# A change to a kernel

A Trainium2 kernel in raw Bass. Each change is traced through the code before it is run; then its result is given, and at the end why.

## The inputs

From the reference program:

~~~python
D_MODEL = 1024
BATCH = 1
SEQ = 1024
DEPTH = 2
GRID_W = 64
CTX_LEN = 256
D_MIX = 1024
HEAD_DIM = 64
EPS = 1e-6
A_GROUPS = 4
A_WIDTH = A_GROUPS * HEAD_DIM
CHUNK = 128
B_HEADS = 8
B_KV_HEADS = 2
B_GROUP = B_HEADS // B_KV_HEADS
B_WIDTH = B_HEADS * HEAD_DIM
B_KV_WIDTH = B_KV_HEADS * HEAD_DIM
Q_BLOCK = 128
ATTN_SCALE = HEAD_DIM ** -0.5
ROPE_THETA = 10000.0
HALF_ROT = HEAD_DIM // 2
ROPE_FREQS = HALF_ROT // 2
C_HEADS = 4
C_WIDTH = C_HEADS * HEAD_DIM
M_CHUNK = 128
F_BIAS_LO = 3.0
F_BIAS_HI = 6.0
SPLIT_SIZES = (A_WIDTH, A_WIDTH, A_WIDTH,
               B_WIDTH, B_KV_WIDTH, B_KV_WIDTH, B_WIDTH,
               C_WIDTH, C_WIDTH, C_WIDTH, C_WIDTH, C_WIDTH, 4 * C_HEADS)
D_IN = 3 * A_WIDTH + 2 * B_WIDTH + 2 * B_KV_WIDTH + 5 * C_WIDTH + 4 * C_HEADS
DEPTH_2 = 1
GLA_HEADS = 4
GLA_DK = 128
GLA_DV = 256
GLA_RANK = 16
GLA_TAU = 16.0
GLA_CHUNK = 64
GLA_QK = GLA_HEADS * GLA_DK
GLA_V = GLA_HEADS * GLA_DV
RET_HEADS = 4
RET_DK = 128
RET_DV = 256
def setup_inputs(seed=0):
    out = dict(first_inputs(seed))
    for name, value in second_inputs(seed + 1).items():
        if name != "x":
            out[name + "_2"] = value
    return out
def setup_inputs(seed=0):
    import zlib
    import numpy as np
    out = dict(_drawn_inputs(seed))
    spreads = {}
    factors = {'b_s': 8.0,
     'g_q': 8.0,
     'g_k': 8.0,
     'g_head': 5.52,
     'b_router_group_2': 3.547,
     'b_router_expert_2': 3.763}
    for name, (base, spread) in spreads.items():
        noise = np.random.default_rng([zlib.crc32(name.encode()), seed]).standard_normal(out[name].shape)
        drawn = base * np.exp(spread * noise) if base else spread * noise
        out[name] = __import__('jax').numpy.asarray(drawn.astype(out[name].dtype))
    for name, factor in factors.items():
        out[name] = (out[name] * factor).astype(out[name].dtype)
    return out
~~~

## The kernel

This version passes the check below. Parts that the changes do not touch are left out, as marked.

~~~python
from contextlib import ExitStack
import numpy as np
import concourse.bass as bass
from concourse import mybir
F32 = mybir.dt.float32
I32 = mybir.dt.int32
U32 = mybir.dt.uint32
ALU = mybir.AluOpType
ACT = mybir.ActivationFunctionType
AX = mybir.AxisListType.X
NC_T = 2
NL_T = 8
NT = NC_T + NL_T
T = NT * 128
ARENA = 53200
# ... lines 16 to 22 left out
class Signal:
    def __init__(self, sem, step):
        self.sem, self.step, self.n, self.at, self.counted = sem, step, 0, {}, False
    def by(self, *key):
        self.n += self.step
        assert self.at.setdefault(key, self.n) == self.n, key
        return self.sem, self.step
    def of(self, *key):
        return self.sem, (self.at[key] if self.counted else self.at.get(key, 1))
class Own:
    def __init__(self, sem):
        self.sem, self.n = sem, 0
# ... lines 35 to 56 left out
def mm(e, out, pairs):
    n = len(pairs)
    for i, (l, r) in enumerate(pairs):
        ins = e.matmul(out, l, r, start=(i == 0), stop=(i == n - 1))
    return ins
def turn(e, pairs, idn):
    for o, i in pairs:
        ins = e.transpose(o, i, idn)
    return ins
def tile(t):
    return slice(t * 128, (t + 1) * 128)
def half(g):
    return slice(g * 512, (g + 1) * 512)
class Arena:
    def __init__(self, arena):
        self.arena, self.at = arena, 0
# ... lines 73 to 82 left out
def lockstep(units):
    units = list(units)
    while units:
        units = [u for u in units if next(u, units) is not units]
def rounds(units):
    units = list(units)
    while units:
        units = [u for u in units if next(u, units) is not units]
        yield
def spread(work, blocks, gaps):
    for gap in gaps:
        for _ in range(gap):
            next(work, None)
        next(blocks, None)
    for _ in work:
        pass
# ... lines 99 to 106 stand in the diff
        for n in range(len(self.sets)):
            for i in (6, 2, 5, 7, 4):
                yield n, i
            if n + 1 < len(self.sets):
                yield n + 1, 1
            yield n, 3
def staggered(units):
    before = None
    for u in units:
        for x in (u, before, u, before):
            if x is not None:
                next(x, None)
        before = u
    next(before, None)
    next(before, None)
def program(nc, I, out):
    with ExitStack() as ctx:
        arena = ctx.enter_context(nc.sbuf_tensor("arena", [128, ARENA], F32))
# ... lines 125 to 142 left out
        P = [psum[:, i, :] for i in range(8)]
        def a_log1p(e, dst, src):
            ao.seq(e, e.activation(dst, src, ACT.Abs))
            ao.seq(e, e.activation(dst, dst, ACT.Exp, scale=-1.0))
            return e.activation(dst, dst, ACT.Ln, bias=1.0)
        def v_logsig(e, dst, x, log1p):
            return e.scalar_tensor_tensor(dst, x, 0.0, log1p, ALU.min, ALU.subtract)
# ... lines 150 to 159 left out
        al = Arena(arena)
        ident, ones, sel4, bsel, small = al(128), al(128), al(4, 128), al(128), al(64)
# ... lines 162 to 172 left out
        wseq = [("ada", 0, g) for g in range(4)]
        for l in range(DEPTH):
            wseq += [("in", l, g) for g in ((1, 0, 2, 5, 3) if l == 0 else (0, 1, 2, 3, 5))]
            wseq += [("ada",) + a for a in ada_later(l)]
            wseq += [("in", l, 4), ("in", l, 6), ("out", l, 0), ("out", l, 1)]
# ... lines 178 to 184 stand in the diff
        wat[("gg", 1)] = wat[("gg", 3)] = wat[("gg", 0)]
        def weight(name, cols):
            return wslot[wat[name]][:, 0:8 * cols].rearrange("p (k n) -> p k n", k=8)
        def load_w(e, name, src, cols, freed=None):
            if freed is not None:
                e.wait_ge(*freed)
            e.dma_start(weight(name, cols), src).then_inc(*w_in_[wat[name]].by(name))
        def w_ready(name):
            return w_in_[wat[name]].of(name)
        proj, turned, prod = signal("pe_projected"), signal("pe_turned"), signal("pe_multiplied")
        acop, aexp, arst = signal("a_copied"), signal("a_exponentials"), signal("a_rstd")
        vsta, vcop, vmul = signal("v_statistics"), signal("v_copied"), signal("v_products")
        gmul = signal("g_products")
# ... lines 198 to 213 left out
        wlr_in, ot_in = landed("lr_weights_landed"), landed("gated_landed")
        ot_out = [landed(f"gated_stored{i}") for i in range(2)]
        nm_in = [landed(f"gate_rows_landed{i}") for i in range(4)]
        part = signal("pe_block_products")
        bcop = signal("a_block_copied")
        bsum = signal("v_block_sums")
        xsum = signal("g_row_sums")
        wsum = signal("v_weight_sums")
        def pe_block(e, f, n, i):
            pair, wk, w, T = f.sets[n]
            x0, x1 = f.rows(pair)
            S, c = f.sums(pair), f.cols
            lo, hi, L, R = slice(0, 4), slice(4, 8), slice(0, c), slice(c, 2 * c)
            left, right, b = {1: (x0[:, lo], w[:, lo, L], 0), 2: (x0[:, hi], w[:, hi, L], 0),
                              3: (S[:, 3], w[:, hi, R], 2), 4: (x1[:, hi], T[:, 2], 3),
                              5: (S[:, 0], T[:, 0], 2), 6: (S[:, 1], T[:, 1], 1), 7: (S[:, 2], w[:, lo, R], 1)}[i]
            if i in (1, 4, 5, 6) and n == 0:
                f.first(e, i)
            if i == 1:
                e.wait_ge(*w_ready(wk))
                if n:
                    e.wait_ge(*bcop.of(f.key, n - 1, 11))
            elif i == 6:
                e.wait_ge(*wsum.of(wk, 2))
                e.wait_ge(*xsum.of(f.key, pair, 2))
                if n:
                    e.wait_ge(*bsum.of(f.key, n - 1, "u3"))
            elif i == 2:
                e.wait_ge(*bcop.of(f.key, n, 1))
            elif i == 5:
                e.wait_ge(*wsum.of(wk, 1))
                e.wait_ge(*xsum.of(f.key, pair, 1))
                if n:
                    e.wait_ge(*bsum.of(f.key, n - 1, 12))
            elif i == 7:
                e.wait_ge(*wsum.of(wk, 3))
                e.wait_ge(*xsum.of(f.key, pair, 3))
                e.wait_ge(*bsum.of(f.key, n, "u2"))
            elif i == 4:
                e.wait_ge(*wsum.of(wk, 4))
                if n:
                    e.wait_ge(*bsum.of(f.key, n - 1, 21))
            else:
                e.wait_ge(*xsum.of(f.key, pair, 4))
                e.wait_ge(*bsum.of(f.key, n, 22))
            for k in range(4):
                ins = e.matmul(P[f.banks[b]][:, 0:c], left[:, k, :], right[:, k, :], start=(k == 0 and i in (1, 4, 5, 6)),
                               stop=(k == 3), skip_group_check=(i in (2, 3, 7)))
            ins.then_inc(*part.by(f.key, n, i))
        def pe_blocks(e, f):
            for n, i in f.order():
                pe_block(e, f, n, i)
                yield
# ... lines 267 to 280 stand in the diff
                e.wait_ge(*part.of(f.key, n, 6))
                if n:
                    e.wait_ge(*bsum.of(f.key, n - 1, 12))
                e.tensor_tensor(u2, Yb, c1, ALU.add).then_inc(*bsum.by(f.key, n, "u2"))
                yield
                e.wait_ge(*part.of(f.key, n, 7))
                e.tensor_tensor(u3, Yb, c1, ALU.add).then_inc(*bsum.by(f.key, n, "u3"))
                yield
                e.wait_ge(*bsum.of(f.key, n, "u3"))
                e.tensor_tensor(f.dst(e, n, 22), Zb, u3, ALU.add).then_inc(*bsum.by(f.key, n, 22))
                yield
                e.wait_ge(*part.of(f.key, n, 4))
                e.tensor_tensor(f.dst(e, n, 21), Wb, u3, ALU.add).then_inc(*bsum.by(f.key, n, 21))
                yield
                e.wait_ge(*part.of(f.key, n, 3))
# ... lines 296 to 311 stand in the diff
                e.wait_ge(*plain)
            e.tensor_tensor(w[:, lo, R], w[:, hi, R], w[:, lo, R], ALU.subtract).then_inc(*wsum.by(wk, 3))
        def g_row_sums(e, f, pair, freed):
            x0, x1 = f.rows(pair)
            S, lo, hi = f.sums(pair), slice(0, 4), slice(4, 8)
            def free(i):
                if freed is not None:
                    e.wait_ge(*part.of(f.key, freed, i))
            free(5)
            e.tensor_tensor(S[:, 0], x1[:, lo], x1[:, hi], ALU.add).then_inc(*xsum.by(f.key, pair, 1))
            free(6)
            e.wait_ge(*xsum.of(f.key, pair, 1))
            e.tensor_tensor(S[:, 1], S[:, 0], x0[:, lo], ALU.subtract).then_inc(*xsum.by(f.key, pair, 2))
            free(7)
            e.tensor_tensor(S[:, 2], x0[:, lo], x1[:, lo], ALU.subtract).then_inc(*xsum.by(f.key, pair, 3))
            free(3)
            e.wait_ge(*xsum.of(f.key, pair, 2))
            e.tensor_tensor(S[:, 3], x0[:, hi], S[:, 1], ALU.subtract).then_inc(*xsum.by(f.key, pair, 4))
        def sp_setup(e):
            for n, (dst, src) in enumerate(((cvec[:, 0], I["c"]), (cvec[:, 1], I["c2"]), (ident, I["k_ident"]),
# ... lines 332 to 334 left out
                e.dma_start(dst, src).then_inc(*(cv_in if n < 2 else const_in).by(n))
# ... lines 336 to 397 left out
        def v_ada_mod(e, n, g, bank):
            dst = (MODs[0], MODs[1], MOD2)[n]
# ... lines 400 to 403 left out
        al.at = top
# ... lines 405 to 409 left out
        al.at = keep + 18212
        n_ss = al(NT)
        bc1, bu2, bu3 = al(256), al(256), al(256)
        al.at = keep + 9252
# ... lines 414 to 416 left out
        def rows(l, t):
            if l == 0:
                return I["ctx"][tile(t), :] if t < NC_T else I["x"][tile(t - NC_T), :]
            return X1[tile(t), :]
# ... lines 421 to 496 left out
        al.at = keep
# ... lines 498 to 511 left out
        def pe_gm_tile(e, l, t):
# ... lines 513 to 526 left out
            if full:
                if t == tiles_of(l)[0]:
                    e.wait_ge(*w_ready(("in", l, 0)))
# ... lines 530 to 538 left out
        def gm_blocks(l):
            def rows(p):
                return [xnT[:, :, tile(t)] for t in (2 * p, 2 * p + 1)]
            def sums(p):
                return bS
            def first(e, i):
                if i == 1:
                    for t in ((2, 3) if l == 0 else ()):
                        e.wait_ge(*acop.of("norm", 0, t))
                        e.wait_ge(*vcop.of("norm", 0, t))
                    e.wait_ge(*acop.of(*(("gmz", 0, 0) if l == 0 else ("kv", l, 0))))
                elif i == 6:
                    e.wait_ge(*acop.of(*(("gmz", 0, 1) if l == 0 else ("kv", l, 1))))
                elif l == 0:
                    e.wait_ge(*acop.of("gmx", 0, 0 if i == 5 else 1))
            def dst(e, n, q):
                t, j, g = 2 + 2 * (n // 2) + q // 10 - 1, q % 10 - 1, n % 2
                if g and j:
                    return KV[:, t, :]
                if t - 4 in tiles_of(l):
                    e.wait_ge(*vmul.of("gmy", l, t - 4))
# ... lines 560 to 566 stand in the diff
            f = gm_blocks(l)
            for t in ((0, 1) if l == 0 else (1,)):
                pe_gm_tile(e, l, t)
            stream = pe_blocks(e, f)
            next(stream)
            for p in range(1, NT // 2 + 1):
                if p < NT // 2:
                    for i in range(14):
                        next(stream, None)
                        if l == 0 and i in (0, 4) and 2 * p + 2 < NT:
                            pe_norm(e, 2 * p + 2 + i // 4)
                else:
                    e.wait_ge(*w_ready(("in", l, 2)))
                    for t in tiles_of(l)[0:2]:
                        e.wait_ge(*(bsum.of(f.key, gm_set(NT - 1, 1), "u3") if t % 2 else bcop.of(f.key, gm_set(NT - 1, 1), 11)))
                        pe_q(e, l, t)
                if p == 1:
                    e.wait_ge(*stage_in.of("gm", l))
                for t in gm_pair(l, p - 1):
# ... lines 586 to 592 left out
                    ins.then_inc(*prod.by("gm", l, t))
# ... lines 594 to 708 left out
            e.tensor_reduce(st[:, 4:8], q4, AX, ALU.add).then_inc(*vsta.by("gm", l, t))
# ... lines 710 to 730 left out
        def v_gm(e, l):
# ... lines 732 to 740 left out
            if l == 0:
# ... lines 742 to 749 left out
                sums = v_blocks(e, f, (0, 1))
            else:
                for _ in gates:
                    pass
                sums = v_blocks(e, f, (0, 1))
# ... lines 755 to 763 left out
            for p in range(1, NT // 2 + 1):
                if p > 1:
                    sums = v_blocks(e, f, (2 * p - 2, 2 * p - 1) if p < NT // 2 else ())
                spread(rounds([v_gm_tile(e, l, t) for t in gm_pair(l, p - 1)]), sums, BLOCK_GAPS)
        al.at = keep
# ... lines 769 to 780 left out
        def qk_parts(t, kind):
            n = 2 if kind == "k" else 8
            x_ = KV[:, t, 0:128] if kind == "k" else qs[:, t % 4, :]
            y_, z_, st = t1b[:, t % 2, 0:64 * n], t2b[:, t % 2, 0:64 * n], stb[:, t % 2, 0:n]
# ... lines 785 to 818 left out
        def a_qk(e, l):
            def norm(t, kind):
                n, x_, y_, z_, st = qk_parts(t, kind)
# ... lines 822 to 854 left out
        def g_qk(e, l):
            def part(t, kind):
                n, x_, y_, z_, st = qk_parts(t, kind)
# ... lines 858 to 879 left out
        def v_qk(e, l):
            e.wait_ge(*qk_in.of("qk", l))
            def part(t, kind):
                n, x_, y_, z_, st = qk_parts(t, kind)
# ... lines 884 to 956 left out
        al.at = mark
# ... lines 958 to 970 left out
        def sp_att(e, l):
            freed = [proj.of("q", l, NT - 1), proj.of("gate", l, NT - 1, 1), proj.of("gate", l, NT - 1, 1)]
# ... lines 973 to 1061 left out
        def v_att(e, l):
            units, last = att_units(l), None
            for u in range(len(units) + 3):
# ... lines 1065 to 1090 left out
                if x >= 0:
# ... lines 1092 to 1104 left out
                    last = vo.did(ins)
# ... lines 1106 to 1119 left out
                        e.wait_ge(*turned.of("P", l, u - 2, att_tiles(l, u - 2) // 2 - 1))
# ... lines 1121 to 1136 left out
        al.at = keep
# ... lines 1138 to 1148 left out
        al.at = chunk_end
# ... lines 1150 to 1155 left out
        al.at = top
# ... lines 1157 to 1371 left out
            turn(e, [(cols_bank(c), stack[:, tile(c)]) for c in range(NT)], ident).then_inc(*turned.by("cols", l))
# ... lines 1373 to 1839 left out
        def g_out(e, l):
            N = len(tiles_of(l))
# ... lines 1842 to 1849 left out
        al.at = top
        xnT_2 = al(8, T)
        mask_at = al.at - 1024
        lmask, AF = al(8, 128), al(8)
        work = al.at
        OT, Yc = al(8, 1024), al(8, 1024)
        ret_work = al.at
# ... lines 1857 to 1859 left out
        al.at = work
        BF, BB, VT, KT, QT = [0, 0], [0, 0], [0, 0], [0, 0], [0, 0]
# ... lines 1862 to 1884 left out
        raw_z = [Sb[:, 0, 2 * f:2 * f + 2, :].rearrange("p a b -> p (a b)") for f in range(4)] + [LRT[:, 512 * f:512 * f + 512] for f in range(2)]
# ... lines 1886 to 1892 left out
        def due(g, slots, after=0):
            return [(h, i) for h in range(4) for i, s in enumerate(slots) if SLOTS * h + s + after == g]
        def due_next(g, slots, after=0):
            first, later = slots
# ... lines 1897 to 2010 left out
        def a_gla_end(e, h, i):
            b_, order = BB[h % 2], back_order()
# ... lines 2013 to 2070 left out
                 ([(b[:, tile(0)], tmb[:, f % 2, 0:128])] if t >= NC_T else []), ident).then_inc(*turned.by("gla", h, f))
# ... lines 2072 to 2099 left out
        def v_gla_back(e, h, n):
            c, dst = back_order()[n], back_state(h, n + 1)
# ... lines 2102 to 2136 left out
        def v_gla_forth(e, h, c):
            dst = Sf[:, (c + 1) % 2, :]
# ... lines 2139 to 2234 left out
        def pe_gla_gg(e, h, i):
            c, part, wg = NC_T + i // 2, i % 2, weight(("gg", h), 256)
# ... lines 2237 to 2311 left out
        def a_gla_out(e, h, c):
            ts, i = tile(c - NC_T), c % 2
            e.wait_ge(*turned.of("gla_o", h, c))
            if h < 3:
                dst = ost[:, i, :].rearrange("p (j t) -> p j t", j=2)
                if h or c >= NC_T + 2:
                    e.wait_ge(*(ot_out[i].of(h, c - 2) if c >= NC_T + 2 else ot_out[i].of(h - 1, NT - 2 + i)))
            else:
                dst = OT[:, 6:8, ts]
# ... lines 2321 to 2422 left out
        def g_gla(e):
            for g in gla_slots():
# ... lines 2425 to 2428 left out
                    if s % 8:
                        g_gla_differences(e, h, s // 8, s % 8 - 1)
                for h, i in due(g, AT_GATE, 1):
# ... lines 2432 to 2553 stand in the diff
        Sbr, Sfr, ggr, accr = al(NL_T, 256), al(2, 256), al(2, 256), al(2, 128)
        gzr = sel4.rearrange("p (i a) b -> p i (a b)", i=2)
        lm = lmask.rearrange("p a b -> p (a b)")
        tmr = lm[:, 0:512].rearrange("p (a b) -> p a b", a=2)
        tz, ty = lm[:, 512:768], lm[:, 768:1024]
# ... lines 2559 to 2568 stand in the diff
            else:
                e.wait_ge(*vmul.of("ret_s", h - 1, NT - 1))
                e.wait_ge(*gmul.of("ret_q", h - 1, NT - 1))
            e.dma_start(rdm, I["k_rdm"][:, h, :]).then_inc(*stage_in.by("rdm", h))
            e.dma_start(rqd, I["k_rqd"][:, :, h, :]).then_inc(*stage_in.by("ret", h))
# ... lines 2574 to 2579 left out
        def pe_ret_in(e, h):
            w, order = weight(("ret", h), 512), back_order()
            e.wait_ge(*w_ready(("ret", h)))
            for p in range(NT + 1):
                if p < NT:
                    c0 = 0 if p >= NC_T else 128
                    if p >= 2:
                        e.wait_ge(*vcop.of("ret", h, p - 2))
                    mm(e, P[p % 2][:, c0:512], [(xnT_2[:, k, tile(order[p])], w[:, k, c0:512]) for k in range(8)]
                       ).then_inc(*proj.by("ret", h, p))
# ... lines 2590 to 2593 left out
                if p:
                    u = p - 1
                    lat, b = u >= NC_T, P[2 + u % 2]
                    e.wait_ge(*(vmul.of("ret_rope", h, u) if lat else acop.of("ret", h, u)))
# ... lines 2598 to 2608 left out
        def a_ret_in(e, h):
            order = back_order()
# ... lines 2611 to 2633 left out
        def v_ret_in(e, h):
            order = back_order()
# ... lines 2636 to 2640 left out
                    e.tensor_copy(Vr[:, order[p], :], P[i][:, 256:512]).then_inc(*vcop.by("ret", h, p))
# ... lines 2642 to 2656 left out
        def g_ret_in(e, h):
            order = back_order()
# ... lines 2659 to 2691 left out
        def v_ret_back(e, h, n):
            order = back_order()
# ... lines 2694 to 2723 left out
            mm(e, P[5][:, 0:256], [(xnT_2[:, k, tile(c)], wg[:, k, :]) for k in range(8)]).then_inc(*proj.by("rg", h, c))
# ... lines 2725 to 2838 left out
            for h in range(4):
                g_ret_in(e, h)
                g_ret_out(e, h)
# ... lines 2842 to 2858 stand in the diff
                e.wait_ge(*vmul.of("hn", t))
                e.dma_start(HN[tile(t), :], Yc[:, t, :]).then_inc(*hn_out[t].by(t))
        OB = [P[1:3], [P[0], P[3]]]
        def pe_out2(e):
            w = [weight(("out2", g), 512) for g in range(2)]
            for t in range(NL_T + 1):
                if t < NL_T:
                    for g in range(2):
# ... lines 2867 to 2884 stand in the diff
                    pe_logits(e, t - 2)
                if t >= 2:
# ... lines 2887 to 2898 left out
        def pe_logits(e, u):
# ... lines 2900 to 2905 left out
            for k in range(8):
                r = 64 * (k % 2)
                ins = e.matmul(P[6][r:r + 36, 0:128], wr[:, k, :], OT[:, k, tile(u)], start=(k < 2), stop=(k >= 6))
            ins.then_inc(*proj.by("logits", u))
        def pe_logits_turn(e, u):
            e.wait_ge(*vsta.of("foldl"))
            e.wait_ge(*acop.of("logits", u))
            if u:
# ... lines 2914 to 2921 stand in the diff
                    u = t - 1
                    e.wait_ge(*turned.of("hn", u, 0))
                    for j in range(4):
                        ins = e.activation(OT[:, j, tile(u)], P[4][:, tile(j)], ACT.Identity,
                                           bias=MOD2[:, 24 + j, 0:1], scale=AF[:, j:j + 1])
                    ins.then_inc(*acop.by("hn", u))
                if t < NL_T:
# ... lines 2929 to 2934 left out
                    a_inv_root(e, s_, 1024).then_inc(*arst.by("out2", t))
            a_logits(e, NL_T - 1)
        def a_logits(e, u):
# ... lines 2938 to 2942 left out
            for r in (0, 64):
                ins = e.activation(lgT[r:r + 36, :], P[6][r:r + 36, 0:128], ACT.Copy)
# ... lines 2945 to 2950 stand in the diff
                if t < NL_T:
                    for g in range(2):
                        e.wait_ge(*proj.of("out2", t, g))
                        e.tensor_tensor(XO[:, t, half(g)], OB[t % 2][g], gtr2[:, half(g)], ALU.mult
# ... lines 2955 to 2957 left out
                        e.tensor_tensor(XO[:, t, half(g)], XO[:, t, half(g)], xr2[:, t % 2, half(g)], ALU.add
# ... lines 2959 to 2968 left out
                if t < NL_T:
                    s_ = ss2[:, t:t + 1]
                    e.wait_ge(*arst.of("out2", t))
                    e.tensor_scalar(Yc[:, t, :], XO[:, t, :], s_, None, ALU.mult).then_inc(*vmul.by("hn", t))
# ... lines 2973 to 2976 left out
        def v_logits(e, u):
            e.wait_ge(*stage_in.of("route"))
            e.wait_ge(*turned.of("logits", u))
            e.tensor_tensor(LG[:, u, :], P[7][:, 36 * u:36 * u + 36], br, ALU.add).then_inc(*vmul.by("logits", u))
# ... lines 2981 to 3014 left out
        al.at = ret_work
        nx, fr, Xi, Fi, xst, rq, xe, vx, wf, zero, FX = [al(32) for _ in range(11)]
        pj, bs, gs, tmp, cb, cx = al(10, 16), al(2, 36), al(3, 32), al(16, 32), al(16, 15), al(32, 14)
        slT, cmp = al(128), al(32, 32)
        assert al.at <= ret_work + 4096
        al.at = ret_work + 4104
        wr, br, rev, tri, iota, tokid, tk, thr = al(8, 36), al(36), al(36), al(128), al(128), al(8), al(2, 8), al(16)
# ... lines 3022 to 3026 left out
        al.at = late + 512
        em, em2, OH, MS, lgT, foldl = al(8, 32), al(8, 32), al(2, 8, 32), al(8, 32), al(128), al(36)
        assert al.at <= ret_work + 8192
        al.at = ret_work
# ... lines 3031 to 3119 left out
        def v_route(e):
# ... lines 3121 to 3178 left out
            e.tensor_copy(ints[:, 0:64].rearrange("p (a b) -> p a b", a=2), gs[:, 0:2, :]).then_inc(*vsta.by("rows"))
# ... lines 3180 to 3191 left out
            e.tensor_copy(base.rearrange("p (a b) -> p a b", a=2)[:, :, 0:32], bs[:, :, 0:32]).then_inc(*vsta.by("base"))
        xb = [Yc[:, 2 + i, :].rearrange("p (k t) -> p k t", k=8) for i in range(2)]
        yo = [Yc[:, 4 + i, :] for i in range(2)]
# ... lines 3195 to 3201 stand in the diff
                    e.wait_ge(*xgu_in[(n - 1) % 2].of(n - 1))
                load_w(e, ("gu", n), I["w_gu"][tile(n), :].rearrange("p (k n) -> p k n", k=8), 512,
                       freed[n] if n < 3 else proj.of("up", n - 3))
                if n >= 4:
                    e.wait_ge(*prod.of("down", n - 4, 1))
                e.dma_start(arena[:, at_dn[n % 4]:at_dn[n % 4] + 2048], I["w_dn"][tile(n), :]).then_inc(*dn_in[n % 4].by(n))
# ... lines 3208 to 3517 left out
def second_inputs(r, x):
# ... lines 3519 to 3525 left out
    part = [np.arange(o[i], o[i + 1]) for i in range(12)]
    gq, gk, gv, gg, lf, lb, rq, rk, rv, rg, mg, mr = part
# ... lines 3528 to 3536 left out
    r["w_out2"] = _groups(x["w_out_2"][0], halves)
# ... lines 3538 to 3617 left out
def _inputs(x):
# ... lines 3619 to 3628 left out
    cols = [[av, au], [az, bk, bv], [bq], [bz], [ck, cv], [co, cz], [cq, cgp]]
    cols = [np.concatenate(c) for c in cols]
# ... lines 3631 to 3674 left out
~~~

## The check

Each version is built for the chip and then run in the instruction-level simulator with its race detector on. The run must end, and the outputs must be finite and agree with the reference within bounds. A version can fail by a data race, a semaphore race, a deadlock, NaN or inf, wrong values, a read of memory that it has not written, or a refusal by the build. The simulator fills memory that was never written with NaN and refuses most reads of bytes that still belong to an earlier tile.

## Change 1, to the kernel above

~~~diff
--- before.py
+++ after.py
@@ -99,8 +99,8 @@
     for _ in blocks:
         pass
 class Blocks:
-    def __init__(self, key, banks, cols, sets, rows, sums, first, dst):
-        self.key, self.banks, self.cols, self.sets = key, banks, cols, sets
+    def __init__(self, key, banks, cols, sets, rows, sums, first, dst, temps):
+        self.key, self.banks, self.cols, self.sets, self.temps = key, banks, cols, sets, temps
         self.rows, self.sums, self.first, self.dst = rows, sums, first, dst
     def order(self):
         yield 0, 1
@@ -178,7 +178,7 @@
         wseq += [("gla", 0), ("gla", 1), ("gg", 0), ("gla", 2), ("gla", 3), ("gg", 2)]
         wseq += [("bg", 0), ("bgm", 0), ("bg", 1), ("ret", 0), ("bgm", 1), ("rg", 0)]
         wseq += [(n, h) for h in range(1, 4) for n in ("ret", "rg")]
-        wseq += [(n, g) for g in range(2) for n in ("br", "brm")]
+        wseq += [("brm", 0), ("br", 0), ("br", 1), ("brm", 1)]
         wseq += [("out2", 0), ("out2", 1)]
         wseq += [("gu", n) for n in range(NB)]
         wat = {name: n % 3 for n, name in enumerate(wseq)}
@@ -267,14 +267,14 @@
         def a_block_first(e, f, n):
             e.wait_ge(*part.of(f.key, n, 1))
             if n:
-                e.wait_ge(*bsum.of(f.key, n - 1, "u3"))
-            e.activation(bc1[:, 0:f.cols], P[f.banks[0]][:, 0:f.cols], ACT.Copy).then_inc(*bcop.by(f.key, n, 1))
+                e.wait_ge(*bsum.of(f.key, n - 1, 21))
+            e.activation(f.temps[0], P[f.banks[0]][:, 0:f.cols], ACT.Copy).then_inc(*bcop.by(f.key, n, 1))
         def a_block_corner(e, f, n):
             e.wait_ge(*part.of(f.key, n, 2))
             e.activation(f.dst(e, n, 11), P[f.banks[0]][:, 0:f.cols], ACT.Copy).then_inc(*bcop.by(f.key, n, 11))
         def v_blocks(e, f, ns):
             c = f.cols
-            u2, u3, c1 = bu2[:, 0:c], bu3[:, 0:c], bc1[:, 0:c]
+            c1, u2, u3 = f.temps
             Yb, Zb, Wb = [P[b][:, 0:c] for b in f.banks[1:]]
             for n in ns:
                 e.wait_ge(*bcop.of(f.key, n, 1))
@@ -296,16 +296,22 @@
                 e.tensor_tensor(f.dst(e, n, 12), Zb, u2, ALU.add).then_inc(*bsum.by(f.key, n, 12))
                 yield
         BLOCK_GAPS = [0, 4, 0, 1, 2, 1, 4, 0, 1, 1]
-        def v_weight_sums(e, wk, w, T, plain):
+        def v_weight_sums(e, wk, w, T, plain, freed=None):
             c = w.shape[2] // 2
             lo, hi, L, R = slice(0, 4), slice(4, 8), slice(0, c), slice(c, 2 * c)
             e.wait_ge(*w_ready(wk))
+            if freed:
+                e.wait_ge(*part.of(*freed, 5))
             e.tensor_tensor(T[:, 0], w[:, lo, R], w[:, lo, L], ALU.subtract).then_inc(*wsum.by(wk, 1))
             yield
             e.wait_ge(*wsum.of(wk, 1))
+            if freed:
+                e.wait_ge(*part.of(*freed, 6))
             e.tensor_tensor(T[:, 1], w[:, hi, R], T[:, 0], ALU.subtract).then_inc(*wsum.by(wk, 2))
             yield
             e.wait_ge(*wsum.of(wk, 2))
+            if freed:
+                e.wait_ge(*part.of(*freed, 4))
             e.tensor_tensor(T[:, 2], w[:, hi, L], T[:, 1], ALU.subtract).then_inc(*wsum.by(wk, 4))
             yield
             if plain:
@@ -560,7 +566,7 @@
                     e.wait_ge(*prod.of("gm", l, t - 4))
                 return zb[:, t % 4, :] if g else vu[:, t % 4, 256 * j:256 * j + 256]
             sets = [(p, ("in", l, g), weight(("in", l, g), 512), bT[g]) for p in range(1, NT // 2) for g in range(2)]
-            return Blocks(("gm", l), (0, 1, 2, 3), 256, sets, rows, sums, first, dst)
+            return Blocks(("gm", l), (0, 1, 2, 3), 256, sets, rows, sums, first, dst, (bc1, bu2, bu3))
         def gm_freed(l, g):
             return part.of(("gm", l), gm_set(NT - 1, g), 3)
         def pe_gm(e, l):
@@ -2432,122 +2438,241 @@
                     g_gla_gate(e, h, NC_T + i)
                 for h, hf in due(g, AT_QF, 1):
                     g_gla_qf(e, h, hf)
+        gdg = lmask
+        lmf = lmask.rearrange("p a b -> p (a b)")
         al.at = ret_work
-        sg2 = al(2, 512)
+        sgg = al(2, 512)
+        zg6 = al(512)
+        al.at = ret_work + 3584
+        mTg, mSg = al(3, 4, 256), al(4, 4, 128)
+        gslot = raw_z + [zg6, arena[:, ret_work + 11320:ret_work + 11832]]
+        al.at = ret_work
+        rslot = [al(512) for _ in range(8)]
+        sgr, ctmp2 = al(2, 512), al(2, 512)
+        mTr, mSr = al(3, 4, 256), al(4, 4, 128)
+        mtr = al(2, 256)
+        assert al.at <= ARENA
+        gtr2 = arena[:, ret_work:ret_work + 1024]
+        MERGE = {"bg": [("bg", 0, 0), ("bgm", 1, 0), ("bg", 1, 0)],
+                 "br": [("brm", 0, 1), ("br", 0, 0), ("brm", 1, 0), ("br", 1, 0)]}
+        def merge_sets(name):
+            return [(w, g, p) for w, g, p0 in MERGE[name] for p in range(p0, 4)]
+        def merge_at(name, w, g, p):
+            return merge_sets(name).index((w, g, p))
+        def merge_slot(name, t):
+            return (gslot if name == "bg" else rslot)[t]
+        def merge_blocks(name):
+            every_set = merge_sets(name)
+            T, S = (mTg, mSg) if name == "bg" else (mTr, mSr)
+            def rows(n):
+                w, g, p = every_set[n]
+                return [xnT_2[:, :, tile(NC_T + t)] if w[-1] == "m" else OT[:, :, tile(t)] for t in (2 * p, 2 * p + 1)]
+            def sums(n):
+                return S
+            def first(e, i):
+                if name == "bg" and i == 1:
+                    e.wait_ge(*ot_in.of("gla"))
+            def dst(e, n, q):
+                w, g, p = every_set[n]
+                t, c = 2 * p + q // 10 - 1, 256 * (q % 10 - 1)
+                if w[-1] == "m":
+                    if g:
+                        e.wait_ge(*gmul.of("merge", name, 0, t))
+                    return merge_slot(name, t)[:, c:c + 256]
+                if name == "bg":
+                    return Yc[:, t, 512 * g + c:512 * g + c + 256]
+                if p or g:
+                    e.wait_ge(*vmul.of("merge", name, *((g, t - 2) if p else (g - 1, t + 6))))
+                return ctmp2[:, t % 2, c:c + 256]
+            sets = [(n, (w, g), weight((w, g), 512), T) for n, (w, g, p) in enumerate(every_set)]
+            temps = (lmf[:, 0:256], lmf[:, 256:512], lmf[:, 512:768]) if name == "bg" else (mtr[:, 0], mtr[:, 1], mtr[:, 0])
+            return Blocks(("merge", name), (0, 1, 2, 3), 256, sets, rows, sums, first, dst, temps)
+        def merge_freed(name, w, g):
+            return part.of(("merge", name), merge_at(name, w, g, 3), 3)
         def sp_merge(e, name):
             if name == "bg":
                 all_met(e, ("gla",))
                 load_w(e, ("bg", 1), I["w_bg"][1], 512, proj.of("gg", 3, NL_T - 1))
                 load_w(e, ("bgm", 1), I["w_bg_m"][1], 512, proj.of("merge_m", "bg", 0, 6))
                 return
-            load_w(e, ("br", 0), I["w_br"][0], 512, proj.of("rg", 2, NT - 1))
-            load_w(e, ("brm", 0), I["w_br_m"][0], 512, proj.of("ret", 3, NT - 1))
+            load_w(e, ("brm", 0), I["w_br_m"][0], 512, proj.of("rg", 2, NT - 1))
+            load_w(e, ("br", 0), I["w_br"][0], 512, proj.of("ret", 3, NT - 1))
             load_w(e, ("br", 1), I["w_br"][1], 512, proj.of("rg", 3, NT - 1))
-            load_w(e, ("brm", 1), I["w_br_m"][1], 512, proj.of("merge_b", "br", 0, 7))
-        ring = {"bg": 4, "br": 3}
-        gdg = lmask
-        def merge_free(e, name, n):
-            if n >= ring[name]:
-                e.wait_ge(*vmul.of("merge", name, n - ring[name]))
+            load_w(e, ("brm", 1), I["w_br_m"][1], 512, merge_freed("br", "brm", 0))
         def merge_m(e, name, g, t):
-            n, wm = 8 * g + t, weight((name + "m", g), 512)
+            wm = weight((name + "m", g), 512)
             if t == 0:
                 e.wait_ge(*w_ready((name + "m", g)))
-            merge_free(e, name, n)
-            mm(e, P[4 + n % ring[name]], [(xnT_2[:, k, tile(NC_T + t)], wm[:, k, :]) for k in range(8)]
+            mm(e, P[4 + t], [(xnT_2[:, k, tile(NC_T + t)], wm[:, k, :]) for k in range(8)]
                ).then_inc(*proj.by("merge_m", name, g, t))
-        def merge_b(e, name, g, t):
-            n, wb = 8 * g + t, weight((name, g), 512)
-            if t == 0:
-                e.wait_ge(*w_ready((name, g)))
-            merge_free(e, name, n)
-            mm(e, P[n % ring[name]], [(OT[:, k, tile(t)], wb[:, k, :]) for k in range(8)]
-               ).then_inc(*proj.by("merge_b", name, g, t))
+        def merge_gates(name, n):
+            every_set = merge_sets(name)
+            if name == "bg" and n < 4:
+                return 0, (2 * n, 2 * n + 1)
+            if name == "br" and n == 0:
+                return 0, (0, 1)
+            w, g, p = every_set[n - 1] if 0 < n <= len(every_set) else ("", 0, 0)
+            return (g, (2 * p, 2 * p + 1)) if w[-1:] == "m" else (0, ())
+        def merge_z(name, g, t):
+            if g == 0 and t in ((6, 7) if name == "bg" else (0, 1)):
+                return P[t if name == "bg" else 4 + t]
+            return merge_slot(name, t)
+        def merge_outs(name, n):
+            w, g, p = merge_sets(name)[n]
+            return (g, (2 * p, 2 * p + 1)) if w[-1] != "m" else (0, ())
         def pe_merge(e, name):
-            if name == "bg":
-                e.wait_ge(*ot_in.of("gla"))
-            for g in range(2):
-                for t in range(NL_T):
-                    turns = g and t >= 2 and name == "br"
-                    if turns and t == 2:
-                        pe_y2_turn(e, 0)
-                    if t >= 2 and (g or name == "br"):
-                        merge_m(e, name, g, t)
-                    if turns:
-                        pe_y2_turn(e, t - 1)
-                    merge_b(e, name, g, t)
-                    if g and t == 0 and name == "br":
-                        pe_gate_row2(e)
-                    if g and t == 1:
-                        merge_m(e, name, g, 0)
-                        merge_m(e, name, g, 1)
+            f = merge_blocks(name)
+            for n, i in f.order():
+                pe_block(e, f, n, i)
+                if name == "br" and i == 4 and n == merge_at("br", "br", 1, 1):
+                    pe_gate_row2(e)
+                if name == "br" and i in (5, 4) and n >= merge_at("br", "br", 1, 2):
+                    pe_y2_turn(e, 2 * (n - merge_at("br", "br", 1, 2)) + (i == 4))
+            if name == "br":
+                for t in (NL_T - 4, NL_T - 3):
+                    pe_y2_turn(e, t)
         def pe_gate_row2(e):
             e.wait_ge(*vsta.of("gate_row2"))
             for j in range(8):
-                ins = e.matmul(P[7 if j >= 4 else 3][:, tile(j % 4)], ones, gdg[:, j, :], start=True, stop=True)
+                ins = e.matmul(P[4 + j // 4][:, tile(j % 4)], ones, gdg[:, j, :], start=True, stop=True)
             ins.then_inc(*prod.by("gate_row2"))
         def pe_y2_turn(e, t):
-            e.wait_ge(*gmul.of("merge", "br", 8 + t))
+            e.wait_ge(*gmul.of("merge", "br", 1, t))
             for h in range(2):
                 if t:
                     e.wait_ge(*(vcop if h else acop).of("y2", t - 1))
-                else:
-                    e.wait_ge(*acop.of("gate_row2"))
-                turn(e, [(P[7 if h else 3][:, tile(j)], Yc[:, t, tile(4 * h + j)]) for j in range(4)], ident
+                turn(e, [(P[6 + h][:, tile(j)], Yc[:, t, tile(4 * h + j)]) for j in range(4)], ident
                      ).then_inc(*turned.by("y2", t, h))
         def a_y2(e, t):
             e.wait_ge(*turned.of("y2", t, 0))
-            e.activation(OT[:, 0:4, tile(t)], P[3].rearrange("p (j t) -> p j t", j=4), ACT.Copy).then_inc(*acop.by("y2", t))
+            e.activation(OT[:, 0:4, tile(t)], P[6].rearrange("p (j t) -> p j t", j=4), ACT.Copy).then_inc(*acop.by("y2", t))
         def v_y2(e, t):
             e.wait_ge(*turned.of("y2", t, 1))
             e.tensor_copy(OT[:, 4:8, tile(t)], P[7].rearrange("p (j t) -> p j t", j=4)).then_inc(*vcop.by("y2", t))
-        def merge_z(name, n):
-            return raw_z[n] if name == "bg" and n < 6 else P[4 + n % ring[name]]
         def a_merge(e, name):
-            for n in range(16):
-                g, t = n // 8, n % 8
-                turns = g and t >= 2 and name == "br"
-                if n == 8 and name == "br":
+            f, tmp = merge_blocks(name), sgg if name == "bg" else sgr
+            N, last = len(f.sets), merge_at(name, name, 1, 0)
+            a_block_first(e, f, 0)
+            for n in range(N):
+                g, ts = merge_gates(name, n)
+                if name == "bg" and n == 0:
+                    for t in ts:
+                        a_log1p(e, tmp[:, t % 2, :], merge_z(name, g, t)).then_inc(*aexp.by("merge", name, g, t))
+                a_block_corner(e, f, n)
+                if name == "br" and n > last + 1:
+                    a_y2(e, 2 * (n - last) - 4)
+                if name == "bg" and n == 0:
+                    for t in ts:
+                        a_merge_exp(e, name, g, t)
+                else:
+                    for t in ts:
+                        if n:
+                            for q in (11, 12) if t % 2 == 0 else (21, 22):
+                                if merge_z(name, g, t) is merge_slot(name, t) and (g or name == "br"):
+                                    e.wait_ge(*(bcop if q == 11 else bsum).of(f.key, n - 1, q))
+                        elif name == "br":
+                            e.wait_ge(*proj.of("merge_m", name, g, t))
+                        if t >= 2 or g:
+                            e.wait_ge(*vsta.of("merge", name, *((g, t - 2) if t >= 2 else (g - 1, t + 6))))
+                        a_log1p(e, tmp[:, t % 2, :], merge_z(name, g, t)).then_inc(*aexp.by("merge", name, g, t))
+                if n + 1 < N:
+                    a_block_first(e, f, n + 1)
+                if not (name == "bg" and n == 0):
+                    for t in ts:
+                        a_merge_exp(e, name, g, t)
+                if name == "br" and n == last + 2:
                     e.wait_ge(*prod.of("gate_row2"))
+                    for t in (0, 1):
+                        e.wait_ge(*gmul.of("merge", "br", 1, t))
                     for h in range(2):
-                        ins = e.activation(gtr2[:, half(h)], P[7 if h else 3], ACT.Copy)
+                        ins = e.activation(gtr2[:, half(h)], P[4 + h], ACT.Copy)
                     ins.then_inc(*acop.by("gate_row2"))
-                if turns and t == 2:
-                    a_y2(e, 0)
-                e.wait_ge(*proj.of("merge_m", name, g, t))
-                if n >= 2:
-                    e.wait_ge(*(vmul if name == "bg" else gmul).of("merge", name, n - 2))
-                a_log1p(e, sg2[:, t % 2, :], merge_z(name, n)).then_inc(*aexp.by("merge", name, n))
-                e.wait_ge(*vsta.of("merge", name, n))
-                e.activation(sg2[:, t % 2, :], sg2[:, t % 2, :], ACT.Exp).then_inc(*aexp.by("merges", name, n))
-                if turns:
-                    a_y2(e, t - 1)
+                if name == "br" and n > last + 1:
+                    a_y2(e, 2 * (n - last) - 3)
+            if name == "br":
+                for t in (NL_T - 4, NL_T - 3):
+                    a_y2(e, t)
+        def a_merge_exp(e, name, g, t):
+            z = merge_slot(name, t)
+            e.wait_ge(*vsta.of("merge", name, g, t))
+            e.activation(z, z, ACT.Exp).then_inc(*aexp.by("merges", name, g, t))
         def v_merge(e, name):
-            for n in range(16):
-                g, t = n // 8, n % 8
-                s = sg2[:, t % 2, :]
-                turns = g and t >= 2 and name == "br"
-                if n == 8 and name == "br":
+            f, tmp = merge_blocks(name), sgg if name == "bg" else sgr
+            T = mTg if name == "bg" else mTr
+            N, last = len(f.sets), merge_at(name, name, 1, 0)
+            def weights(n, after):
+                w, g, p = merge_sets(name)[n]
+                plain = proj.of("merge_m", "br", 0, 1) if w == "brm" and g == 0 else None
+                return v_weight_sums(e, (w, g), weight((w, g), 512), T, plain, after)
+            for _ in weights(0, None):
+                pass
+            for n in range(N):
+                g, ts = merge_gates(name, n)
+                new = weights(n + 1, (f.key, n)) if n + 1 < N and f.sets[n + 1][1] != f.sets[n][1] else iter(())
+                sums = v_blocks(e, f, (n,))
+                next(sums)
+                for t in ts:
+                    s = merge_slot(name, t)
+                    e.wait_ge(*aexp.of("merge", name, g, t))
+                    v_logsig(e, s, merge_z(name, g, t), tmp[:, t % 2, :]).then_inc(*vsta.by("merge", name, g, t))
+                if name == "br" and n == last:
                     for j in range(8):
                         ins = e.tensor_scalar(gdg[:, j, :], ident, MOD2[:, 16 + j, 0:1], None, ALU.mult)
                     ins.then_inc(*vsta.by("gate_row2"))
-                if turns and t == 2:
-                    v_y2(e, 0)
-                e.wait_ge(*aexp.of("merge", name, n))
-                v_logsig(e, s, merge_z(name, n), s).then_inc(*vsta.by("merge", name, n))
-                if turns:
-                    v_y2(e, t - 1)
-                e.wait_ge(*aexp.of("merges", name, n))
-                e.wait_ge(*proj.of("merge_b", name, g, t))
-                e.tensor_tensor(Yc[:, t, half(g)] if name == "bg" else s, P[n % ring[name]], s, ALU.mult
-                                ).then_inc(*vmul.by("merge", name, n))
+                next(sums)
+                if name == "br" and n > last + 1:
+                    v_y2(e, 2 * (n - last) - 4)
+                next(sums)
+                next(new, None)
+                next(new, None)
+                next(sums)
+                next(new, None)
+                for _ in sums:
+                    pass
+                for _ in new:
+                    pass
+                if name == "br" and n > last + 1:
+                    v_y2(e, 2 * (n - last) - 3)
+                g, ts = merge_outs(name, n)
+                for t in ts:
+                    if name == "bg" and g == 0:
+                        continue
+                    s = merge_slot(name, t)
+                    for q in (12,) if t % 2 == 0 else (21, 22):
+                        e.wait_ge(*bsum.of(f.key, n, q))
+                    if t % 2 == 0:
+                        e.wait_ge(*bcop.of(f.key, n, 11))
+                    e.wait_ge(*aexp.of("merges", name, g, t))
+                    y_ = Yc[:, t, half(g)]
+                    e.tensor_tensor(*((y_, y_, s) if name == "bg" else (s, ctmp2[:, t % 2, :], s)), ALU.mult
+                                    ).then_inc(*vmul.by("merge", name, g, t))
+            if name == "br":
+                for t in (NL_T - 4, NL_T - 3):
+                    v_y2(e, t)
         def g_merge(e, name):
-            for n in range(16):
-                g, t = n // 8, n % 8
-                if name == "br":
-                    y_ = Yc[:, t, half(g)]
-                    e.wait_ge(*vmul.of("merge", name, n))
-                    e.tensor_tensor(y_, y_, sg2[:, t % 2, :], ALU.add).then_inc(*gmul.by("merge", name, n))
+            f = merge_blocks(name)
+            N = len(f.sets)
+            def outs(n):
+                g, ts = merge_outs(name, n)
+                for t in ts:
+                    y_, s = Yc[:, t, half(g)], merge_slot(name, t)
+                    if name == "br":
+                        e.wait_ge(*vmul.of("merge", name, g, t))
+                        e.tensor_tensor(y_, y_, s, ALU.add).then_inc(*gmul.by("merge", name, g, t))
+                    elif g == 0:
+                        for q in (12,) if t % 2 == 0 else (21, 22):
+                            e.wait_ge(*bsum.of(f.key, n, q))
+                        if t % 2 == 0:
+                            e.wait_ge(*bcop.of(f.key, n, 11))
+                        e.wait_ge(*aexp.of("merges", name, g, t))
+                        e.tensor_tensor(y_, y_, s, ALU.mult).then_inc(*gmul.by("merge", name, g, t))
+            if name == "bg":
+                e.wait_ge(*ot_in.of("gla"))
+            for n in range(N):
+                g_row_sums(e, f, n, n - 1 if n else None)
+                if n:
+                    outs(n - 1)
+            outs(N - 1)
         al.at = ret_work
         Vr, KD, qTr, kTr = al(NT, 256), al(NT, 2, 128), al(NL_T * 128), al(T)
         rope2, rdm, rqd, rkd = al(2, 256), al(128), al(2, 128), small[:, 0:16]
@@ -2559,10 +2684,10 @@
         QFr, rst2 = rope2, small[:, 16:32]
         def sp_ret(e, h):
             load_w(e, ("ret", h), I["w_ret"][h], 512,
-                   (proj.of("merge_b", "bg", 0, 7), proj.of("ret", 0, NT - 1), proj.of("rg", 0, NT - 1),
+                   (merge_freed("bg", "bg", 0), proj.of("ret", 0, NT - 1), proj.of("rg", 0, NT - 1),
                     proj.of("rg", 1, NT - 1))[h])
             load_w(e, ("rg", h), I["w_rg"][h], 256,
-                   proj.of("merge_b", "bg", 1, 7) if h == 0 else proj.of("ret", h - 1, NT - 1))
+                   merge_freed("bg", "bg", 1) if h == 0 else proj.of("ret", h - 1, NT - 1))
             if h == 0:
                 all_met(e, ("merged", "bg"))
                 e.dma_start(rkd, I["k_rkd"]).then_inc(*stage_in.by("rkd"))
@@ -2842,17 +2967,18 @@
         al.at = ret_work
         al.at = ret_work + 1024
         xr2, sq2, ss2 = al(2, 1024), al(1024), al(NL_T)
-        gtr2 = arena[:, ret_work + 8192 + 2048:ret_work + 8192 + 3072]
         XO = xnT_2.rearrange("p k t -> p (k t)")[:, 0:8192].rearrange("p (t n) -> p t n", t=8)
         gtr3 = xnT_2.rearrange("p k t -> p (k t)")[:, 8192:9216]
         def sp_out2(e):
-            load_w(e, ("out2", 0), I["w_out2"][0], 512, proj.of("merge_m", "br", 0, 7))
-            load_w(e, ("out2", 1), I["w_out2"][1], 512, proj.of("merge_b", "br", 1, 7))
+            load_w(e, ("out2", 0), I["w_out2"][0], 512, merge_freed("br", "br", 0))
+            load_w(e, ("out2", 1), I["w_out2"][1], 512, merge_freed("br", "br", 1))
             e.wait_ge(*acop.of("gate_row2"))
             for t in range(NL_T):
                 if t == 2:
                     sp_route(e)
-                if t >= 2:
+                if t < 2:
+                    e.wait_ge(*gmul.of("merge", "br", 1, 5 + 2 * t))
+                else:
                     e.wait_ge(*vmul.of("out2x", t - 2, 1))
                 e.dma_start(xr2[:, t % 2, :], X2[tile(t), :]).then_inc(*rows_in[t % 2].by("res2", t))
             for t in range(NL_T):
@@ -2867,18 +2993,17 @@
                         if t >= 2:
                             e.wait_ge(*vmul.of("out2g", t - 2, g))
                         elif t:
-                            e.wait_ge(*acop.of("y2", NL_T - 1))
-                            e.wait_ge(*vcop.of("y2", NL_T - 1))
+                            e.wait_ge(*(bsum if g else bcop).of(("merge", "br"), len(merge_sets("br")) - 1, 21 if g else 11))
                         else:
                             e.wait_ge(*w_ready(("out2", g)))
-                            e.wait_ge(*vmul.of("merge", "br", 13 + g))
+                            e.wait_ge(*bsum.of(("merge", "br"), len(merge_sets("br")) - 1, 12 if g else "u3"))
                         if g == 0:
                             e.wait_ge(*acop.of("y2", t))
                             e.wait_ge(*vcop.of("y2", t))
                         mm(e, OB[t % 2][g], [(OT[:, k, tile(t)], w[g][:, k, :]) for k in range(8)]
                            ).then_inc(*proj.by("out2", t, g))
-                        if t == 0 and g == 0:
-                            pe_y2_turn(e, NL_T - 1)
+                        if t < 2 and g:
+                            pe_y2_turn(e, NL_T - 2 + t)
                         if g == 0 and t >= 2:
                             pe_logits(e, t - 2)
                 else:
@@ -2914,8 +3039,9 @@
                 e.wait_ge(*vmul.of("logits", u - 1))
             e.matmul(P[7][:, 36 * u:36 * u + 36], lgT, foldl, start=True, stop=True).then_inc(*turned.by("logits", u))
         def a_out2(e):
-            a_y2(e, NL_T - 1)
             for t in range(NL_T + 1):
+                if t < 2:
+                    a_y2(e, NL_T - 2 + t)
                 if t >= 2:
                     a_logits(e, t - 2)
                 if t:
@@ -2945,6 +3071,7 @@
             ins.then_inc(*acop.by("logits", u))
         def v_out2(e):
             e.tensor_tensor(foldl, ident[:, 0:36], ident[:, 64:100], ALU.add).then_inc(*vsta.by("foldl"))
+            v_y2(e, NL_T - 2)
             v_y2(e, NL_T - 1)
             e.wait_ge(*acop.of("gate_row2"))
             for t in range(NL_T + 1):
@@ -3195,7 +3322,7 @@
         hd = [Yc[:, 0, 256 * i:256 * i + 256] for i in range(2)]
         hT = [Yc[:, 0, 512 + 256 * i:768 + 256 * i].rearrange("p (f t) -> p f t", f=2) for i in range(2)]
         def sp_experts(e):
-            freed = [proj.of("merge_m", "br", 1, 7), proj.of("out2", 7, 0), proj.of("out2", 7, 1)]
+            freed = [merge_freed("br", "brm", 1), proj.of("out2", 7, 0), proj.of("out2", 7, 1)]
             e.wait_ge(*proj.of("logits", NL_T - 1))
             for n in range(NB):
                 if n >= 3:
~~~

### Trace

1. Hunks in order.
- `Blocks` gains `temps`.
- `wseq` puts `("brm", 0)` before `("br", 0)`.
- `a_block_first` waits `bsum` 21 in place of `"u3"` and writes `f.temps[0]`. `v_blocks` takes c1, u2, u3 from temps.
- `v_weight_sums` gains `freed`. gm passes `(bc1, bu2, bu3)`.
- The merges are rewritten as block products on P[0..3]. They use slot buffers, mT*/mS*, ctmp2, P[4..5] for br's z and gate_row2, P[6..7] for bg's z and for y2, and new keys on vmul, gmul, vsta and aexp.
- sp_ret, sp_out2 and sp_experts take new freed keys. gtr2 moves to ret_work.
- pe_out2, a_out2 and v_out2 now handle y2 tiles 6 and 7.

2. Do the weight slots still agree with the loads? Slots are n % 3. The tail is rg2, ret3, rg3, brm0, br0, br1, brm1, out2-0, out2-1, gu0.
- brm0 takes rg2's slot, and its load waits `proj.of("rg", 2, NT - 1)`. br0 takes ret3's and br1 takes rg3's, each with that wait.
- brm1 takes brm0's (`merge_freed("br", "brm", 0)`). out2-0 takes br0's, out2-1 takes br1's, and gu0 takes brm1's.
- For bg, ret0 takes bg0's slot and rg0 takes bg1's, with matching waits. All agree.

3. Does `mm(e, P[4 + t]` overrun eight banks? pe_merge no longer calls merge_m, so the remaining calls are in left-out lines. For bg, the old merge_m with n >= 4 waited `vmul.of("merge", name, n - 4)`. That is produced only after pe_merge, so calling it during gla would have hung. Tiles 4 to 7 of bg must therefore come from another routine. For br only tiles 0 and 1 are called ahead, in P[4] and P[5] as before.

4. br temps are `(mtr[:, 0], mtr[:, 1], mtr[:, 0])`, so c1 and u3 share bytes. Is c1 lost early? u2 reads c1, then u3 = Yb + c1 overwrites it in place. u3 waits `part` 7, and PE issues 7 only after `bsum.of(f.key, n, "u2")`, so u2 has completed. The next c1 write waits `bsum` n-1, 21. Vector emits 22 before 21, so both readers of u3 are finished. The u2 reuse waits 12 of n-1. The alias holds.

5. For gm the same change makes Scalar wait 21. That needs part(n-1, 4), which PE issues before (n, 1), so the block chain has no cycle. Whether a gm round between 22 and 21 waits on a later Scalar instruction depends on left-out lines of a_gm.

6. br sets: brm0 p1..3 are n 0..2, br0 is 3..6, brm1 is 7..10, br1 is 11..14, and last = 11.
- n=0: ACT does first(0), corner (part 2), log1p of t 0 and 1 from P[4] and P[5] after proj merge_m, first(1), then the exps. Vector does u2, logsig 0 and 1, u3, 22, 21, 12. first(1) needs only 21, which follows aexp already issued. PE (0,3) waits 22, and (1,1) waits bcop(0,11). Everything moves.
- n=3: gates for 6 and 7 wait bcop/bsum of n=2, and vmul for t 0 and 1 waits exps issued at n=0.
- n=7: corner waits `gmul` (br,0,0), issued by GpSimd in outs(3) after row sums 4. That is earlier, so there is no cycle.

7. ctmp2 has two slots. The write for t waits `vmul` (g, t-2), and for p=0, g=1 it waits (0, t+6). At n=11 those are t 6 and 7 of n=6, which are the last readers of those slots. This closes.

8. bg has 12 sets. n=0..3 gate g=0 from raw slots and P[6], P[7]. n=5..8 gate g=1 once 11/12 or 21/22 of n-1 landed. The slot overwrite in bgm1 waits `gmul` (bg,0,t), produced in outs(0..3) during n=1..4. The test `merge_z(...) is merge_slot(...)` compares the same list elements, so it is true for slots. GpSimd touches only Yc and the SBUF slots, never PSUM.

9. Weight sums for the next set: T0 waits part(n,5), T1 part(n,6), T2 part(n,4), the exact readers of T[0], T[1] and T[2]. Overwriting w[lo,R] waits `wsum` 2, after wsum 1 read it, and for brm0 also waits the plain merge_m of tile 1. PE 7 waits wsum 3, whose value comes after 4's. This closes.

10. gate_row2: PE writes P[4] and P[5] at n=12 after i=4, waiting `vsta` gate_row2. Vector increments that at n=11, after its g=0 logsigs, which waited on ACT's reads. ACT copies into gtr2 (rslot 0 and 1) at n=13 after gmul (1,0) and (1,1), the final users.

11. y2 turns: n=13 gives t 0 and 1, n=14 gives 2 and 3, after the loop 4 and 5, and pe_out2 does 6 and 7. Turn 1 waits vcop y2 0, which Vector does after u3 of n=13, and PE 7 precedes turn 1. Turn 2 needs gmul(1,2), from outs(12) after row sums 13. No cycle. OT tile t is overwritten only after set 11 + t//2 was read by PE, and GpSimd's row sums precede its gmul.

12. out2 banks: t=0 uses P[1] (waits u3) and P[2] (waits 12). t=1 uses P[0] (waits corner 11) and P[3] (waits 21). Each is that bank's last reader. Vector waits turn 7 before out2g(0); PE reaches turn 7 without needing out2g. ACT does a_y2(6) before any wait on out2x. logits(0) in P[6] comes when PE reaches t=2, beside a_y2(7) reading P[6]. ACT runs a_y2(7) ahead of hn 0; the wait in pe_logits is left out.

13. out2 overlays: xr2[0] is rslot 2 and 3, loaded after gmul(1,5). xr2[1] is rslot 4 and 5, after gmul(1,7). sp_route writes over ctmp2, mTr and mSr only after the gmul(1,7) wait, which follows every block. sq2 covers rslot 6 and 7, behind v_y2(7). This closes.

14. Start of br: Vector writes mTr and GpSimd writes mSr over the ret work area (kTr, Sbr) with only `w_ready` or no wait. Sbr's PE readers for head 3 must be finished. Whether the last ret instruction on Vector and GpSimd follows them is in left-out lines. bg's GpSimd has an explicit ot_in wait; br has none. OT reads for br0 (n=3) follow part(2,5), which depends on bcop and bsum issued after ACT's and Vector's ret work, so those are ordered.

15. Space: the br layout ends at ret_work + 11776, under the assert. gslot[7] ends 56 floats higher. The old ret layout ends near there, and ret_work itself cannot be formed.

16. Weighing: no printed line gives a certain fault. The riskiest new access with printed evidence is the c1/u3 alias, closed by PE 7's wait on `"u2"` and the wait on 21. The residual risk is a data race of mSr or mTr against the end of ret, then a hang in gm. The forecast is a pass.

Verdict before the run: it passes the check (chance of passing: 69 in 100).

### Result

The version passed the check. It also gave the right result on a Trainium2 chip.

## Why change 1 passed

A near version failed with a data race:

~~~text
RaceCondition: Single-core race (core 0)
WRITE(arena) without proper synchronization with prior op READ(arena) which is Pool instruction #905, but this WRITE is only synchronized with Pool instructions through #904. The current op is SDMA packets on HWDGE queue of SP (qSPDynamicHW) engines 0,1,2,3,4,5,6,7,8,9,10,11,12,13,14,15 (#276 on engine 0).
Prior Instruction I-34990 :  PL TensorTensor wait:S[v_products]>=888 out=[dt.float32@arena_set+37688:[[53200, 128], [1, 512]]] in=[dt.float32@arena_set+37688:[[53200, 128], [1, 512]], dt.float32@arena_set+43320:[[53200, 128], [1, 512]]] op=AluOpType.add  update:S[g_products]++1
[cut]
~~~

From that version to this one:

~~~diff
--- before.py
+++ after.py
@@ -2977,5 +2977,7 @@
                 if t == 2:
                     sp_route(e)
-                if t >= 2:
+                if t < 2:
+                    e.wait_ge(*gmul.of("merge", "br", 1, 5 + 2 * t))
+                else:
                     e.wait_ge(*vmul.of("out2x", t - 2, 1))
                 e.dma_start(xr2[:, t % 2, :], X2[tile(t), :]).then_inc(*rows_in[t % 2].by("res2", t))
~~~

The load into `xr2` was the most fragile place. `rslot` starts at `ret_work` and `xr2` at `ret_work + 1024`, so `xr2[:, 0]` covers slots 2 and 3, and `xr2[:, 1]` covers slots 4 and 5. The GpSimd adds still read those slots as the merge ends. `gmul.of("merge", "br", 1, 5 + 2 * t)` holds the loads until tiles 5 and 7 have been added.

The near version lacked only that wait. Its message shows an HWDGE write over a Pool add reading 37688 and 43320. Yc ends at `ret_work`, so the difference, 5632, gives t + g = 5. The likely add is g=1, t=4, on slot 4, hit by the second load; the message gives no tile.

"Only synchronized through #904" fits. SP had waited on `merge_freed("br", "br", 1)`, which is product 3 of set 14, and that product needs GpSimd's last row sum of set 14. `outs(13)`, with tiles 4 and 5, is issued just after it. Tiles 2 and 3, from `outs(12)`, came before and were already covered.

The rule comes from the message and the code: a DMA write that SP issues needs a semaphore wait covering every earlier read of its bytes by a compute engine. The Trainium skill makes engines independent unless a semaphore joins them.

The trace in hindsight. The forecast was right. Step 13 decided it, giving both slot pairs and both waits.

Step 8 is false in "GpSimd touches only Yc and the SBUF slots": `g_row_sums` also reads OT and xnT_2 rows and writes mSg. PSUM stays untouched. Step 6's "first(1) needs only 21" leaves out the wait on `part` (1, 1) in `a_block_first`; that product waits for the corner copy that Scalar issued earlier, so no cycle follows.

Step 16 named the c1/u3 alias as riskiest, while the near run points to the `xr2` load; the alias does close as step 4 says.

Step 13's list for `sp_route` is unsupported: the printed route layouts end by `ret_work + 8192`, and mSr starts at 9216.

Steps 3, 5, 12, 13, 14 and 15 leaned on left-out lines. The pass settles for the checker the feared gm hang, the mTr/mSr race at the end of ret, and space; the chip's right result is separate evidence.

To carry over. When a change lets a later DMA buffer overlay slots of an earlier stage, map the buffer onto those slots and check that its wait covers the last reader on every engine. A wait on matmul products covers GpSimd's work only up to the last GpSimd instruction that PE had waited for, directly or through other engines, when it issued those products.
